# A change to a kernel

A Trainium2 kernel in raw Bass. Each change is traced through the code before it is run; then its result is given, and at the end why.

## The inputs

From the reference program:

~~~python
D_MODEL = 1024
BATCH = 1
SEQ = 256
DEPTH = 1
DEC_BATCH = 8
DEC_SEQ = 4
PAST_LEN = 2048
PAGE_SIZE = 128
N_META = 16
D_MIX = D_MODEL
D_A = 3 * D_MIX // 8
D_B = D_MIX // 4
D_C = D_MIX - D_A - D_B
N_BLK_A = 8
BLK_A = D_A // N_BLK_A
CONV_A = 4
RG_C = 8.0
CONV_B = 31
N_HEADS_C = 4
DV_C = D_C // N_HEADS_C
DK_C = DV_C // 2
D_QK_C = N_HEADS_C * DK_C
GATE_RANK = 16
GATE_TAU = 16.0
CHUNK_C = 64
D_IN = 2 * D_A + 2 * D_B + 2 * D_QK_C + 2 * D_C + GATE_RANK
N_EXPERTS = 32
TOP_K = 4
D_FF = D_MODEL
SWIGLU_LIMIT = 7.0
SWIGLU_ALPHA = 1.702
MOE_BLOCK = 128
DEEPNORM_ALPHA = (2 * DEPTH) ** 0.25
DEEPNORM_BETA = (8 * DEPTH) ** -0.25
LN_EPS = 1e-5
kernel_name = "hymba_rglru_conformer_gla_moe_step"
~~~

The reference program's inputs, by name, type and shape:

~~~text
x_prompt: float32 [1, 256, 1024]
x_sample: float32 [8, 4, 1024]
state_conv_a: float32 [1, 8, 3, 384]
state_rglru: float32 [1, 8, 384]
state_conv_b: float32 [1, 8, 30, 256]
state_gla: float32 [1, 8, 4, 48, 96]
meta_tokens: float32 [16, 1024]
ln0_g: float32 [1024]
ln0_b: float32 [1024]
w_in: float32 [1, 1024, 2448]
conv_a_w: float32 [1, 4, 384]
conv_a_b: float32 [1, 384]
w_rg: float32 [1, 8, 48, 48]
b_rg: float32 [1, 384]
w_ig: float32 [1, 8, 48, 48]
b_ig: float32 [1, 384]
lru_lambda: float32 [1, 384]
conv_b_w: float32 [1, 31, 256]
conv_b_b: float32 [1, 256]
ln_b_g: float32 [1, 256]
ln_b_b: float32 [1, 256]
w_gate2: float32 [1, 16, 192]
b_gate: float32 [1, 192]
gla_norm_g: float32 [1, 96]
w_out: float32 [1, 1024, 1024]
ln1_g: float32 [1, 1024]
ln1_b: float32 [1, 1024]
router_w: float32 [1, 1024, 32]
router_b: float32 [1, 32]
moe_w1: float32 [1, 32, 1024, 2048]
moe_b1: float32 [1, 32, 2048]
moe_w2: float32 [1, 32, 1024, 1024]
moe_b2: float32 [1, 32, 1024]
ln2_g: float32 [1, 1024]
ln2_b: float32 [1, 1024]
~~~

## The kernel

This version passes the check below. Parts that the changes do not touch are left out, as marked.

~~~python
from contextlib import ExitStack
import concourse.bass as bass
from concourse import mybir
from concourse.alu_op_type import AluOpType as ALU
F32 = mybir.dt.float32
I32 = mybir.dt.int32
U32 = mybir.dt.uint32
ACT = mybir.ActivationFunctionType
AX = mybir.AxisListType
P = 128
D = 1024
KT = D // P
SEQ, META = 256, 16
NSEQ, DSEQ = 8, 4
SAMP = NSEQ * DSEQ
TOUT = SEQ + SAMP
TALL = TOUT + META
T2 = SAMP + META
DA, DB, DC = 384, 256, 384
MA, MB, MC = DA // P, DB // P, DC // P
# ... lines 21 to 26 left out
NE, TOPK = 32, 4
DF = 1024
# ... lines 29 to 42 left out
SLOT = 2048
CAP = 64
PASSES = -(-TOUT // CAP)
PAIRS = NE // 2
TILES = (2, 0, 1)
# ... lines 48 to 55 stand in the diff
class Steps:
    def __init__(self, eng, own):
        self.eng, self.own, self.count, self.last = eng, own, {}, None
    def do(self, ins, sem=None):
        if isinstance(sem, tuple):
            ins.then_inc(sem[0], 1)
            self.last = sem
            return
        sem = self.own if sem is None else sem
        ins.then_inc(sem, 1)
        self.count[id(sem)] = self.count.get(id(sem), 0) + 1
        self.last = (sem, self.count[id(sem)])
    def settle(self):
        self.eng.wait_ge(*self.last)
    def then(self, ins, sem=None):
        self.do(ins, sem)
        self.settle()
def build_kernel(nc, x_prompt, x_sample, state_conv_a, state_rglru, state_conv_b, state_gla, meta_tokens, ln0_g, ln0_b,
# ... lines 74 to 77 left out
    with ExitStack() as ctx:
        def sb(name, shape, dt=F32):
            return ctx.enter_context(nc.sbuf_tensor(name, shape, dt))
        def sem(name):
            return ctx.enter_context(nc.semaphore(name))
        W_MEM = 44200
        ring = sb("ring", [P, W_MEM])
        xt = sb("xt", [P, 3, D])
        lnbc = sb("lnbc", [P, 2, D])
        hT = sb("hT", [P, KT, TALL])
        ident = sb("ident", [P, P])
        ones = sb("ones", [P, P])
        upper = sb("upper", [P, P])
# ... lines 91 to 97 left out
        wr = sb("wr", [P, KT, NE])
        rb = sb("rb", [P, NE])
        io32 = sb("io32", [P, NE])
        io64 = sb("io64", [P, CAP])
        iraw = sb("iraw", [P, CAP], I32)
# ... lines 103 to 119 left out
        yT = part("mixer", KT, TOUT)
        colA = part("mixer", MA, 40)
        colB = part("mixer", MB, 34)
        lncol = part("mixer", 16)
        wbd_flat = part("mixer", 2 * MA * DA)
        wbd = wbd_flat.rearrange("p (g k c) -> p g k c", g=2, k=MA)
        o_sb = wbd_flat[:, 0:MC * DC].rearrange("p (t c) -> p t c", t=3)
        r_sb = wbd_flat[:, MC * DC:(MC + 2) * DC].rearrange("p (t c) -> p t c", t=2)
        tsq = part("mixer", MA, TALL)
        tsq_flat = tsq.rearrange("p a b -> p (a b)")
        cneg = part("mixer", 4, MA)
        uP = part("mixer", MB, WB - 1 + META + SEQ)
        uS = part("mixer", MB, NSEQ, WB - 1 + DSEQ)
# ... lines 133 to 182 left out
        xc = in_ring(MA, TALL)
        ra = in_ring(MA, TALL)
        iu = in_ring(MA, TALL)
# ... lines 186 to 188 left out
        placed = {name: (c0, n) for name, c0, n in blocks}
        win, spans, off = {}, [], 0
        for name in ("qk", "vr", "ga", "vbgb", "xa", "z"):
            n = placed[name][1]
            spans.append((off, off + KT * n, last_job[name]))
            win[name] = ring[:, off:off + KT * n].rearrange("p (k n) -> p k n", n=n)
            off += KT * n
# ... lines 196 to 201 left out
        xT = hT.rearrange("p a b -> p (a b)")[:, 0:2 * KT * 2 * CAP].rearrange("p (q k c) -> p q k c", q=2, k=KT)
        pick = part("moe", 3, 2 * CAP)
        put = part("moe", 3, 2 * CAP)
# ... lines 205 to 210 left out
        b1_sb = part("moe", 2 * DF)
        bsel = part("moe", 2, CAP)
        posm = part("moe", 3, PASSES * NE + 2)
        gates = part("moe", 3, NE)
# ... lines 215 to 218 left out
        i8f = part("moe", 3, TOPK)
        e4 = part("moe", 3, TOPK)
        sm = part("moe", 3, 4)
        oh = part("moe", 3, TOPK * NE)
        ohg = part("moe", 3, TOPK * NE)
        M = part("moe", 3, NE)
        nmx = part("moe", 4)
        bank = [ctx.enter_context(nc.psum_tensor(f"bank{n}", [P, 512], F32)) for n in range(8)]
# ... lines 227 to 241 left out
        w_used = sem("w_used")
# ... lines 243 to 253 left out
        a_ready, h_ready = sem("a_ready"), sem("h_ready")
        uc_ready, sq_ready, dn_ready, yb_ready = sem("uc_ready"), sem("sq_ready"), sem("dn_ready"), sem("yb_ready")
        rg_ready, S0_decayed = sem("rg_ready"), sem("S0_decayed")
        vm_ready, ya_ready, o_ready = sem("vm_ready"), sem("ya_ready"), sem("o_ready")
        outcols_ready = sem("outcols_ready")
# ... lines 259 to 265 stand in the diff
        pick_ready, bsel_ready, put_ready = sem("pick_ready"), sem("bsel_ready"), sem("put_ready")
        gather_full, xT_ready = sem("gather_full"), sem("xT_ready")
        g1_ready, l1_ready, t_done = sem("g1_ready"), sem("l1_ready"), sem("t_done")
        sg_ready, act_ready = sem("sg_ready"), sem("act_ready")
        actT_full, actT_ready = sem("actT_full"), sem("actT_ready")
        putT_full, putT_ready = sem("putT_full"), sem("putT_ready")
        out_ready = sem("out_ready")
        comb_full, y_added = sem("comb_full"), sem("y_added")
        ln2_stats, y_hat = sem("ln2_stats"), sem("y_hat")
        y_done = [sem(f"y_done{t}") for t in range(3)]
        def filled(eng, job):
            eng.wait_ge(bank_full, J[job] + 1)
        def copied(eng, job):
            eng.wait_ge(bank_read[J[job] % 8], J[job] // 8 + 1)
        def bk(job):
            return bank[J[job] % 8]
        def read_of(job):
            return bank_read[J[job] % 8], J[job] // 8 + 1
        block = ctx.enter_context(nc.Block())
        rows = [P, P, SAMP]
        rows0 = [P, P, T2]
        cols = [(0, P), (P, 2 * P), (2 * P, 2 * P + SAMP)]
# ... lines 288 to 295 left out
        def _(sp):
# ... lines 297 to 302 left out
            def load_win(name):
                c0, n = placed[name]
                sp.dma_start(win[name], w_in[0, :, c0:c0 + n].rearrange("(k p) n -> p k n", p=P)).then_inc(ld_win[name], 16)
# ... lines 306 to 309 left out
            for n, a in enumerate((conv_a_b, b_rg, b_ig, lru_lambda)):
# ... lines 311 to 315 left out
            for n, a in enumerate((conv_b_b, ln_b_g, ln_b_b)):
# ... lines 317 to 321 left out
            sp.dma_start(lnbc[:, 0, :], ln0_g.rearrange("(a c) -> a c", a=1).to_broadcast([P, D])).then_inc(ld_ln, 16)
            sp.dma_start(lnbc[:, 1, :], ln0_b.rearrange("(a c) -> a c", a=1).to_broadcast([P, D])).then_inc(ld_ln, 16)
            sp.dma_start(wr[:, :, :], router_w[0].rearrange("(k p) e -> p k e", p=P)).then_inc(ld_router, 16)
            sp.dma_start(rb[:, :], router_b.to_broadcast([P, NE])).then_inc(ld_router, 16)
# ... lines 326 to 333 left out
            sp.wait_ge(ya_ready, MA)
# ... lines 335 to 339 left out
            sp.dma_start(lnbc[:, 0, :], ln1_g.to_broadcast([P, D])).then_inc(ld_ln, 16)
            sp.dma_start(lnbc[:, 1, :], ln1_b.to_broadcast([P, D])).then_inc(ld_ln, 16)
            filled(sp, "P11")
# ... lines 343 to 347 left out
            sp.dma_start(b1_sb[0:NE, :], moe_b1[0]).then_inc(ld_moe, 16)
# ... lines 349 to 353 left out
            sp.dma_start(lnbc[:, 0, :], ln2_g.to_broadcast([P, D])).then_inc(ld_ln, 16)
            sp.dma_start(lnbc[:, 1, :], ln2_b.to_broadcast([P, D])).then_inc(ld_ln, 16)
# ... lines 356 to 366 left out
                        dst = ring[:, s * SLOT:(s + 1) * SLOT]
                        if c >= 8:
                            dst = dst.rearrange("p (t c) -> p t c", t=2)
                        sp.wait_ge(w_used, PIECES * n + k - SLOTS + 1)
                        sp.dma_start(dst, src).then_inc(w_full[s], 16)
# ... lines 372 to 378 stand in the diff
                    with sp.Fori(0, NE // GROUP) as g:
                        load_group(GROUP * g, NE * r + GROUP * g)
            for t in TILES:
                sp.wait_ge(y_done[t], 1)
                dst = y_prompt[0, t * P:(t + 1) * P, :] if t < 2 else y_sample.rearrange("b t c -> (b t) c")
                sp.dma_start(dst, Y[0:rows[t], t, :]).then_inc(out_stored, 16)
# ... lines 385 to 387 left out
        def _(pool):
# ... lines 389 to 391 left out
            st.do(pool.memset(ones[:, :], 1.0))
# ... lines 393 to 407 left out
            for g, w in enumerate((w_rg, w_ig)):
# ... lines 409 to 419 left out
            pool.dma_start(gnorm[:, :], gla_norm_g[0:1, :].to_broadcast([P, DV])).then_inc(ld_gnorm, 16)
# ... lines 421 to 423 left out
            st.do(pool.memset(upper[:, :], 1.0))
            st.do(pool.memset(smask[:, :], 1.0))
            st.then(pool.memset(sseq[:, :], 1.0))
            st.do(pool.affine_select(out=upper[:, :], in_=upper[:, :], compare_op=ALU.is_ge, fill=0.0, base=0,
# ... lines 428 to 440 left out
            st.then(pool.iota(iraw[:, 0:CAP], pattern=[[1, CAP]], base=0, channel_multiplier=0))
            st.do(pool.tensor_copy(io64[:, :], iraw[:, 0:CAP]), moe_consts)
# ... lines 443 to 446 left out
            for t in range(3):
                pool.wait_ge(xhat_ready, t + 1)
                for half in ("X%da" % t, "X%db" % t) if t < 2 else ("X2",):
                    filled(pool, half)
                n = rows0[t]
                st.then(pool.tensor_tensor(xt[0:n, t, :], xt[0:n, t, :], lnbc[0:n, 0, :], ALU.mult))
                st.do(pool.tensor_tensor(xt[0:n, t, :], xt[0:n, t, :], lnbc[0:n, 1, :], ALU.add), h0_ready)
            copied(pool, "SA")
# ... lines 455 to 524 left out
        def _(act):
# ... lines 526 to 569 left out
            for m in range(MA):
# ... lines 571 to 574 left out
                st.do(act.activation(xaS[:, m, :, WA - 1:], b[:, SEQ:TOUT].rearrange("p (s t) -> p s t", t=DSEQ), ACT.Copy),
                      read_of(f"XA{m}"))
            act.wait_ge(G_ready, 1)
            it = 1.0 / TAU
            def exps(e, sign, biased, bias0, whole):
                for p in range(2):
                    for n, (c0, c1) in enumerate(biased):
                        st.do(act.activation(e[:, p, c0:c1], G[:, p, c0:c1], ACT.Exp, bias=gcol[:, p, bias0 + n:bias0 + n + 1],
# ... lines 583 to 585 left out
            exps(E[0], 1.0, cols[0:2], 0, (SEQ, TOUT, None))
            exps(E[1], -1.0, cols[0:2], 2, (SEQ, TOUT, None))
# ... lines 588 to 592 left out
            exps(E[1], -1.0, cols[0:2] + [(TOUT, TALL)], 4, (SEQ, TOUT, gl[:, :, SEQ:TOUT]))
            for m in range(MB):
                filled(act, f"GB{m}")
                st.do(act.activation(sgb[:, m, :], bk(f"GB{m}")[:, 0:TALL], ACT.Sigmoid), read_of(f"GB{m}"))
            filled(act, "VR2")
            st.do(act.activation(v_sb[0:T2, 2, :], bk("VR2")[0:T2, 0:DC], ACT.Copy))
            st.do(act.activation(r2[0:SAMP, :], bk("VR2")[64:64 + SAMP, 0:DC], ACT.Silu), read_of("VR2"))
            filled(act, "V0")
            st.do(act.activation(v_sb[:, 0, :], bk("V0")[:, 0:DC], ACT.Copy), read_of("V0"))
            for g, dst in (("RG", ra), ("IG", iu)):
                for m in range(MA):
                    filled(act, f"{g}{m}")
                    c = 5 if g == "RG" else 6
                    st.do(act.activation(dst[:, m, :], bk(f"{g}{m}")[:, 0:TALL], ACT.Sigmoid, bias=colA[:, m, c:c + 1]),
                          read_of(f"{g}{m}"))
            filled(act, "V1")
            st.do(act.activation(v_sb[:, 1, :], bk("V1")[:, 0:DC], ACT.Copy), read_of("V1"))
            act.wait_ge(lam_ready, 1)
            st.settle()
            for m in range(MA):
                st.do(act.activation(tsq[:, m, :], ra[:, m, :], ACT.Tanh, scale=cneg[:, 1, m:m + 1]))
            st.settle()
            for m in range(MA):
# ... lines 616 to 618 left out
            def gelu(m):
                filled(act, f"GA{m}")
                st.do(act.activation(yT[:, m, :], bk(f"GA{m}")[:, 0:TOUT], ACT.Gelu_apprx_tanh), read_of(f"GA{m}"))
            def transposed_o(t):
                filled(act, f"YC{t}")
                st.do(act.activation(yT[:, MA + MB:, cols[t][0]:cols[t][1]],
                                     bk(f"YC{t}")[:, 0:MC * P].rearrange("p (k c) -> p k c", c=P)[:, :, 0:rows[t]], ACT.Copy),
                      read_of(f"YC{t}"))
            for m in range(MA):
                gelu(m)
            for t in range(2):
                filled(act, f"R{t}")
                st.do(act.activation(r_sb[0:rows[t], t, :], bk(f"R{t}")[0:rows[t], 0:DC], ACT.Silu), read_of(f"R{t}"))
            filled(act, "O2q")
            for o in range(2):
                st.do(act.activation(o_sb[0:SAMP, 2, :].rearrange("p (a b e) -> p a b e", b=2, e=DV)[:, :, o, :],
                                     bk("O2q")[o * SAMP:(o + 1) * SAMP, 0:2 * DV].rearrange("p (a e) -> p a e", a=2), ACT.Copy),
                      read_of("O2q") if o else None)
            for job, dst, n, w in (("OA", packOA, 36, DA), ("OB", packOB, 62, DB)):
                filled(act, job)
                st.do(act.activation(dst, bk(job)[0:n, 0:w], ACT.Copy), read_of(job))
            copied(act, "MU")
# ... lines 641 to 643 left out
            copied(act, "VAR")
            st.do(act.activation(brst[:, :], brst[:, :], ACT.Sqrt), b_root)
            transposed_o(2)
            transposed_o(0)
            act.wait_ge(dn_ready, 1)
# ... lines 649 to 658 stand in the diff
                st.do(act.activation(hT[:, k0:k0 + nk, cols[t][0]:cols[t][1]],
                                     bk(job)[:, 0:nk * w].rearrange("p (k c) -> p k c", c=w), ACT.Copy), read_of(job))
            def exp_top(n, t):
                act.wait_ge(top_ready, n + 1)
                st.do(act.activation(e4[:, t, :], v8[:, t, 0:TOPK], ACT.Exp, bias=sm[:, t, 0:1]), top_exp)
            root(2, 0, 1)
            transposed_h("H2", 2, 0, 8)
            root(0, 1, 1)
            transposed_h("H0a", 0, 0, 4)
            transposed_h("H0b", 0, 4, 4)
            root(1, 2, 1)
            transposed_h("H1a", 1, 0, 4)
# ... lines 671 to 677 stand in the diff
            act.activation(putT[0:NE, 0:2 * P], bank[3][0:NE, 0:2 * P], ACT.Copy).then_inc(out_ready, 1)
            act.activation(putT[0:NE, 2 * P:3 * P], bank[3][0:NE, 2 * P:3 * P], ACT.Copy).then_inc(putT_ready, 1)
            with act.Fori(0, n_pass) as r:
                with act.Fori(0, NE // GROUP) as g:
                    for q in range(2):
                        pi = r * PAIRS + 2 * g + q
                        for j in range(2):
                            n = 2 * pi + j
# ... lines 686 to 688 left out
                            act.activation(actT[:, :, :], bank[3][:, :].rearrange("p (k c) -> p k c", c=P), ACT.Copy
                                           ).then_inc(actT_ready, 1)
                            if j == 1:
                                act.wait_ge(putT_full, pi + 2)
                                act.activation(putT[:, :], bank[3][:, 0:3 * P], ACT.Copy).then_inc(putT_ready, 1)
                            act.wait_ge(w_used, PIECES * n + PIECES)
                            for h in range(2):
                                act.activation(eout[64 * j:64 * j + 64, h, :], bank[4][64 * h:64 * h + 64, :], ACT.Copy
                                               ).then_inc(out_ready, 1)
# ... lines 698 to 704 left out
        def _(dve):
            st = Steps(dve, dve_step)
            def row_stats(src, t, n, signal):
                for c in range(2):
                    st.do(dve.bn_stats(stat[0:n, t, c, :], src[0:n, t, c * 512:(c + 1) * 512]))
                st.settle()
                st.then(dve.bn_aggr(mv[0:n, t, :], stat[0:n, t, :, :].rearrange("p a b -> p (a b)")))
                st.do(dve.tensor_scalar(rst[0:n, t, 0:1], mv[0:n, t, 1:2], EPS, None, ALU.add), var_ready)
                dve.wait_ge(std_ready, st.count[id(var_ready)])
                st.then(dve.reciprocal(rst[0:n, t, 0:1], rst[0:n, t, 0:1]))
                st.do(dve.scalar_tensor_tensor(rst[0:n, t, 1:2], mv[0:n, t, 0:1], -1.0, rst[0:n, t, 0:1], ALU.mult, ALU.mult),
                      signal)
            def layer_norm(src, t, n, signal):
                for c in range(2):
                    st.do(dve.bn_stats(stat[0:n, t, c, :], src[0:n, t, c * 512:(c + 1) * 512]))
                st.settle()
                st.then(dve.bn_aggr(mv[0:n, t, :], stat[0:n, t, :, :].rearrange("p a b -> p (a b)")))
                st.do(dve.tensor_scalar(rst[0:n, t, 0:1], mv[0:n, t, 1:2], EPS, None, ALU.add), var_ready)
# ... lines 723 to 725 left out
                st.then(dve.reciprocal(rst[0:n, t, 0:1], rst[0:n, t, 0:1]))
                st.do(dve.scalar_tensor_tensor(src[0:n, t, :], src[0:n, t, :], rst[0:n, t, 0:1], lnbc[0:n, 1, :],
                                               ALU.mult, ALU.add), signal)
# ... lines 729 to 733 left out
            st.then(dve.tensor_copy(lncol[:, :], bk("LNC")[:, 0:16]), read_of("LNC"))
            def scaled(job, t, k0, nk, w):
                filled(dve, job)
                c0 = cols[t][0]
                for k in range(nk):
                    st.do(dve.tensor_scalar(hT[:, k0 + k, c0:c0 + w], bk(job)[:, k * w:(k + 1) * w],
                                            lncol[:, k0 + k:k0 + k + 1], lncol[:, 8 + k0 + k:9 + k0 + k], ALU.mult, ALU.add),
                          read_of(job) if k == nk - 1 else None)
# ... lines 742 to 745 left out
            st.then(dve.tensor_copy(colA[:, :, :], bk("SA")[:, 0:MA * 40].rearrange("p (m c) -> p m c", m=MA)), read_of("SA"))
            filled(dve, "SB")
            st.then(dve.tensor_copy(colB[:, :, :], bk("SB")[:, 0:MB * 34].rearrange("p (m c) -> p m c", m=MB)), read_of("SB"))
            lam = colA[:, :, 7]
            st.then(dve.tensor_scalar(cneg[:, 3, :], lam, -1.0, 0.0, ALU.mult, ALU.max))
            st.do(dve.scalar_tensor_tensor(cneg[:, 2, :], cneg[:, 3, :], 2.0, lam, ALU.mult, ALU.add), lam_in)
# ... lines 752 to 841 left out
            dve.wait_ge(a_ready, MA)
# ... lines 843 to 886 left out
                    st.do(dve.tensor_tensor(o_sb[0:n, c, :], o_sb[0:n, c, :], bk("O2s")[0:n, 0:DC], ALU.add), read_of("O2s"))
# ... lines 888 to 914 left out
            for m in range(MA):
                copied(dve, f"GA{m}")
                st.do(dve.tensor_tensor(yT[:, m, :], yT[:, m, :], xc[:, m, META:], ALU.mult), ya_ready)
            st.settle()
# ... lines 919 to 925 left out
            state_out("ST0", 0)
# ... lines 927 to 930 left out
            st.settle()
            mean_squares(0)
            filled(dve, "MU")
            for m in range(MB):
                st.do(dve.scalar_tensor_tensor(uc[:, m, :], bk("MU")[:, 0:TOUT], -1.0 / DB, uc[:, m, :], ALU.mult, ALU.add),
                      read_of("MU") if m else None)
            mean_squares(2)
            mean_squares(1)
            st.then(dve.tensor_scalar(rsq[:, :, :], rsq[:, :, :], 1.0 / DV, EPS, ALU.mult, ALU.add), o_root_in)
            filled(dve, "VAR")
            st.do(dve.tensor_scalar(brst[:, :], bk("VAR")[:, 0:TOUT], 1.0 / DB, EPS, ALU.mult, ALU.add), read_of("VAR"))
            dve.wait_ge(o_root, 1)
            st.then(dve.reciprocal(rsq[:, :, :], rsq[:, :, :]))
# ... lines 944 to 947 left out
            st.then(dve.reciprocal(brst[:, :], brst[:, :]))
            st.do(dve.tensor_tensor(uc[:, :, :], uc[:, :, :], brst[:, :].unsqueeze(1).to_broadcast([P, MB, TOUT]), ALU.mult),
                  dn_ready)
            finish_outputs(1)
            state_out("ST1", 1)
# ... lines 953 to 955 left out
            def ln1(i, t):
                n = rows[t]
                dve.wait_ge(h0_ready, t + 1)
                if t == 2:
                    copied(dve, "P2")
                    st.do(dve.scalar_tensor_tensor(xt[0:n, t, :], xt[0:n, t, :], ALPHA, p2[0:n, :], ALU.mult, ALU.add))
                else:
                    for c in range(2):
                        job, w = f"P{t}{c}", slice(c * 512, (c + 1) * 512)
                        filled(dve, job)
                        st.do(dve.scalar_tensor_tensor(xt[0:n, t, w], xt[0:n, t, w], ALPHA, bk(job)[0:n, :], ALU.mult, ALU.add),
                              read_of(job))
                st.settle()
                dve.wait_ge(ld_ln, 64)
                layer_norm(xt, t, n, h1_ready)
            def top(t):
                n = rows[t]
                filled(dve, f"LG{t}")
                st.then(dve.tensor_tensor(lg[0:n, t, :], bk(f"LG{t}")[0:n, 0:NE], rb[0:n, :], ALU.add), read_of(f"LG{t}"))
                st.then(dve.max(v8[:, t, :], lg[:, t, :]))
                st.do(dve.tensor_scalar(sm[:, t, 0:1], v8[:, t, 0:1], -1.0, None, ALU.mult), top_ready)
                st.then(dve.max_index(i8u[:, t, :], v8[:, t, :], lg[:, t, :]))
                st.then(dve.tensor_copy(i8f[:, t, :], i8u[:, t, 0:TOPK]))
                st.then(dve.tensor_tensor(oh[:, t, :].rearrange("p (k e) -> p k e", e=NE),
                                          io32[:, :].unsqueeze(1).to_broadcast([P, TOPK, NE]),
                                          i8f[:, t, :].unsqueeze(2).to_broadcast([P, TOPK, NE]), ALU.is_equal))
                st.then(dve.tensor_reduce(M[:, t, :], oh[:, t, :].rearrange("p (k e) -> p e k", e=NE), AX.X, ALU.add))
                st.do(dve.tensor_scalar(M[:, t, :], M[:, t, :], valid[:, t:t + 1], None, ALU.mult), mask_ready)
            ln1(0, 2)
            dve.wait_ge(moe_cleared, 4)
            dve.wait_ge(moe_consts, 5)
            dve.wait_ge(ld_router, 32)
            top(2)
            ln1(1, 0)
# ... lines 990 to 1013 stand in the diff
                dve.wait_ge(comb_full, n_before + q + 1)
# ... lines 1015 to 1044 stand in the diff
                            dve.wait_ge(w_used, PIECES * n + KT)
                            dve.tensor_scalar(g1[:, :], bank[0][:, :], LIMIT, None, ALU.min).then_inc(g1_ready, 1)
                            dve.tensor_scalar(l1[:, :], bank[1][:, :], LIMIT, -LIMIT, ALU.min, ALU.max).then_inc(l1_ready, 1)
                            dve.wait_ge(l1_ready, n + 1)
                            dve.scalar_tensor_tensor(l1[:, :], l1[:, :], 1.0, g1[:, :], ALU.add, ALU.mult).then_inc(t_done, 1)
# ... lines 1050 to 1052 left out
                            make_bsel(e + 1, 1 - j)
                            for t in range(3):
                                ins = dve.tensor_scalar(put[:, t, j * CAP:(j + 1) * CAP], io64[:, :], posm[:, t, bass.ds(n, 1)],
                                                        gates[:, t, bass.ds(e, 1)], ALU.is_equal, ALU.mult)
                            ins.then_inc(put_ready, 1)
# ... lines 1058 to 1065 stand in the diff
                    add_pair(2 * i + c, n_pass * (6 * PAIRS))
                dve.wait_ge(y_added, n_pass * (6 * PAIRS) + 2 * i + 2)
                if t == 2:
                    row_stats(Y, t, rows[t], ln2_stats)
                else:
                    layer_norm(Y, t, rows[t], y_done[t])
        @block.tensor
        def _(pe):
            def job(name, emit):
                n = J[name]
                assert n == job.n, name
                job.n += 1
                if n >= 8:
                    copied(pe, JOBS[n - 8])
                emit(bk(name)).then_inc(bank_full, 1)
            job.n = 0
            def chain(out, pairs):
                for n, (a, b) in enumerate(pairs):
                    ins = pe.matmul(out, a, b, start=n == 0, stop=n == len(pairs) - 1)
                return ins
            def transposes(parts):
                for out, src, k in parts:
# ... lines 1088 to 1101 left out
            for name in ("X0a", "X0b", "X1a", "X1b", "X2"):
                copied(pe, name)
            def project(name, block_, c, w, n):
                job(name, lambda b: chain(b[0:w, 0:n], [(win[block_][:, k, c:c + w], hT[:, k, 0:n]) for k in range(KT)]))
            def project_heads(name, c, n):
                def emit(b):
                    for k in range(KT):
                        for q in range(2):
                            cc = c + q * DK
                            ins = pe.matmul(b[64 * q:64 * q + 64, 0:n], win["qk"][:, k, cc:cc + 64], hT[:, k, 0:n],
                                            start=k == 0, stop=k == KT - 1)
                    return ins
                job(name, emit)
            def project_rows(name, t, c):
                c0 = cols[t][0]
                n = rows[t]
                job(name, lambda b: chain(b[0:n, 0:DC], [(hT[:, k, c0:c0 + n], win["vr"][:, k, c:c + DC]) for k in range(KT)]))
# ... lines 1119 to 1122 left out
            copied(pe, "Z")
            pe.wait_ge(ld_gate, 16 * 5)
            for p in range(2):
                def emit(b, p=p):
                    for q in range(2):
                        c = (2 * p + q) * DK
                        ins = pe.matmul(b[64 * q:64 * q + 64, 0:TALL], wg2[0:RANK, c:c + 64], zT[0:RANK, :], start=True, stop=True)
                    return ins
                job(f"G{p}", emit)
# ... lines 1132 to 1135 left out
            job("SA", lambda b: transposes([(b[:, m * 40:(m + 1) * 40], packA[:, m * P:(m + 1) * P], 40) for m in range(MA)]))
            pe.wait_ge(ld_packB, 16 * 4)
            job("SB", lambda b: transposes([(b[:, m * 34:(m + 1) * 34], packB[:, m * P:(m + 1) * P], 34) for m in range(MB)]))
            pe.wait_ge(ld_packS, 16)
            job("SS", lambda b: transposes([(b[:, (2 * a + m) * 120:(2 * a + m + 1) * 120], packS[:, a, m * P:(m + 1) * P], 120)
                                            for a in range(2) for m in range(MB)]))
# ... lines 1142 to 1157 left out
            pe.wait_ge(xc_ready, MA)
# ... lines 1159 to 1172 left out
            def scores_jobs(c):
                c0, c1 = cols[c]
                n = rows[c]
                for o, par in enumerate("eo"):
                    def emit(b):
                        for p in range(2):
                            r = slice(64 * o, 64 * o + DK)
                            ins = pe.matmul(b[0:n, p * n:(p + 1) * n], kc[r, p, c0:c1], qc[r, p, c0:c1], start=True, stop=True)
                        return ins
                    job(f"SC{c}{par}", emit)
            def outputs_jobs(c):
                c0, c1 = cols[c]
                n = rows[c]
                copied(pe, f"SC{c}e")
                copied(pe, f"SC{c}o")
                if c == 2:
# ... lines 1189 to 1199 left out
                    job("O2q", emit_q)
                    job("O2s", emit_s)
                    return
                for o, par in enumerate("eo"):
                    def emit(b):
                        for p in range(2):
                            h, r = 2 * p + o, slice(64 * o, 64 * o + DK)
                            out = b[0:n, p * DV:(p + 1) * DV]
                            pe.matmul(out, sc[:, h, :], v_sb[0:n, c, h * DV:(h + 1) * DV], start=True, stop=False)
                            ins = pe.matmul(out, q_sb[r, p, c0:c1], Sp[r, p, :], start=False, stop=True)
                        return ins
                    job(f"O{c}{par}", emit)
            def state_job(name, c, r0, r1):
                copied(pe, f"KT{c}")
                def emit(b):
                    for h in range(NH):
                        base, p = head(h)
                        ins = pe.matmul(b[base:base + 64, p * DV:(p + 1) * DV], kT_sb[r0:r1, c, p, base:base + 64],
                                        v_sb[r0:r1, c, h * DV:(h + 1) * DV], start=True, stop=True)
                    return ins
                job(name, emit)
            def sample_state_jobs(p):
                pe.wait_ge(vm_ready, p + 1)
                for a in range(2):
                    def emit(b):
                        for q in range(2):
                            ins = pe.matmul(b[64 * q:64 * q + 64, 0:4 * DV], kT_sb[0:SAMP, 2, p, 64 * q:64 * q + 64],
                                            vm[0:SAMP, q, 4 * a:4 * a + 4, :], start=True, stop=True)
                        return ins
                    job(f"W{p}{a}", emit)
            def y_c_job(t, n_ready):
                pe.wait_ge(o_ready, n_ready)
                n = rows[t]
# ... lines 1233 to 1237 left out
            copied(pe, "VR2")
# ... lines 1239 to 1242 left out
            copied(pe, "V0")
            copied(pe, "STM")
            outputs_jobs(0)
            keys_job(1)
            state_job("ST0", 0, 0, P)
# ... lines 1248 to 1250 left out
            copied(pe, "V1")
            copied(pe, "ST0")
            outputs_jobs(1)
            state_job("ST1", 1, 0, P)
            pe.wait_ge(outcols_ready, 2)
            job("OA", lambda b: transposes([(b[0:36, m * P:(m + 1) * P], oaT[:, m, :], P) for m in range(MA)]))
# ... lines 1257 to 1281 stand in the diff
                    job(f"P{t}{c}", lambda b: chain(b[:, :], [(yT[:, k, cols[t][0]:cols[t][1]], wout[:, k, c * 512:(c + 1) * 512])
                                                              for k in range(KT)]))
            def h_job(name, t, k0, nk, n_ready):
                pe.wait_ge(h1_ready, n_ready)
                w = rows[t]
# ... lines 1287 to 1296 stand in the diff
            logits_job(2, "H2")
            p_jobs(1)
            h_job("H0a", 0, 0, 4, 2)
            h_job("H0b", 0, 4, 4, 2)
            logits_job(0, "H0a", "H0b")
            h_job("H1a", 1, 0, 4, 3)
# ... lines 1303 to 1339 stand in the diff
                    uses = (r * (NE // GROUP) + g) * (GROUP * PIECES // SLOTS)
                    for q in range(2):
                        pi = r * PAIRS + 2 * g + q
                        for j in range(2):
                            n = 2 * pi + j
                            def slot_of(c):
# ... lines 1346 to 1360 stand in the diff
                                        c = at_ + (2 * b + h) * 512
                                        ins = pe.matmul(bank[b][64 * h:64 * h + 64, :], xT[:, q, k, j * CAP:(j + 1) * CAP],
# ... lines 1363 to 1372 stand in the diff
                            ins.then_inc(actT_full, 1)
                            pe.wait_ge(actT_ready, n + 1)
                            if j == 1:
                                pe.wait_ge(put_ready, n + 1)
                                for t in range(3):
                                    ins = pe.transpose(bank[3][:, t * P:(t + 1) * P], put[:, t, :], ident[:, :])
                                ins.then_inc(putT_full, 1)
                                pe.wait_ge(out_ready, 2 * n + 1)
                            for k in range(KT):
                                if k % 2 == 0:
                                    at_ = slot_of(8 + k // 2)
                                for h in range(2):
                                    c = at_ + k % 2 * D + h * 512
                                    a = actT[:, k % 4, (k // 4) * CAP:(k // 4 + 1) * CAP]
                                    ins = pe.matmul(bank[4][64 * h:64 * h + 64, :], a, ring[:, c:c + 512],
# ... lines 1388 to 1394 stand in the diff
        "moe_b1", "moe_w2", "moe_b2", "ln2_g", "ln2_b"]
_OUTS = [(1, SEQ, D), (NSEQ, DSEQ, D), (1, 1, WA - 1, DA), (1, 1, DA), (1, 1, WB - 1, DB), (1, 1, NH, DK, DV),
         (1, NSEQ, WA - 1, DA), (1, NSEQ, DA), (1, NSEQ, WB - 1, DB), (1, NSEQ, NH, DK, DV)]
def kernel(**inputs):
    import numpy as _np
# ... lines 1400 to 1407 left out
    for i, shape in enumerate(_OUTS):
# ... lines 1409 to 1412 left out
~~~

## The check

Each version is built for the chip and then run in the instruction-level simulator with its race detector on. The run must end, and the outputs must be finite and agree with the reference within bounds. A version can fail by a data race, a semaphore race, a deadlock, NaN or inf, wrong values, a read of memory that it has not written, or a refusal by the build. The simulator fills memory that was never written with NaN and refuses most reads of bytes that still belong to an earlier tile. The race detector takes semaphore waits and drains, with what follows from them, as order. Queue order serves between TensorE's matmuls and transposes, except in the row-tile case below; on another engine it does not order a compute instruction's write after an earlier compute instruction's read, whatever the distance. It also counts as data races, when nothing orders them, two engines on one PSUM bank and 32-partition quadrant, reads included; two matmuls from different row tiles of one tiling mode into one bank and quadrant; and two Pool instructions in which different Q7 cores both read or both write the same 16 partitions, the cores being counted from each operand's start partition. A wait on an engine's compute instruction covers its earlier compute instructions. Most reads of SBUF or PSUM bytes last written under another tensor's name are refused, padding included.

## Change 1, to the kernel above

~~~diff
--- before.py
+++ after.py
@@ -48,8 +48,8 @@
 JOBS = ["LNC", "X0a", "X0b", "X1a", "X1b", "X2", "Z", "Q0", "G0", "G1", "Q1", "K0", "K1", "SA", "SB", "SS",
         "XA0", "XA1", "XA2", "GB0", "VB0", "GB1", "VB1", "VR2", "V0", "RG0", "RG1", "RG2", "IG0", "IG1", "IG2",
         "V1", "GA0", "GA1", "GA2", "KT2", "SC2e", "SC2o", "R0", "STM", "KT0", "SC0e", "SC0o", "R1", "O0e", "O0o",
-        "KT1", "ST0", "SC1e", "SC1o", "O2q", "O2s", "O1e", "O1o", "ST1", "OA", "OB", "MU", "VAR", "YC2", "YC0",
-        "W00", "W01", "W10", "W11", "P2", "YC1", "P00", "P01", "H2", "LG2", "P10", "P11", "H0a", "H0b", "LG0",
+        "KT1", "ST0", "SC1e", "SC1o", "O2q", "O2s", "O1e", "O1o", "ST1", "OA", "OB", "MU", "W00", "W01", "VAR", "YC2",
+        "YC0", "P2", "YC1", "W10", "W11", "P00", "P01", "H2", "LG2", "P10", "P11", "H0a", "H0b", "LG0",
         "H1a", "H1b", "LG1", "POS"]
 J = {name: n for n, name in enumerate(JOBS)}
 ST_OUT = 1 + 2 * NH + 4 + 1 + NSEQ
@@ -259,7 +259,7 @@
         h1_ready = sem("h1_ready")
         top_ready, top_exp = sem("top_ready"), sem("top_exp")
         mask_ready, routed, y_started = sem("mask_ready"), sem("routed"), sem("y_started")
-        gates_ready = sem("gates_ready")
+        gates_ready, counts_full = sem("gates_ready"), sem("counts_full")
         moe_consts, moe_cleared, ix_ready = sem("moe_consts"), sem("moe_cleared"), sem("ix_ready")
         ld_router = sem("ld_router")
         st_out, out_stored = sem("st_out"), sem("out_stored")
@@ -372,7 +372,7 @@
             load_group(0, 0, SLOTS)
             with sp.Fori(1, NE // GROUP) as g:
                 load_group(GROUP * g, GROUP * g)
-            sp.wait_ge(routed, 2)
+            sp.wait_ge(routed, 1)
             n_pass = sp.value_load(npass[0:1, 0:1], min_val=1, max_val=PASSES)
             with sp.If(n_pass > 1):
                 with sp.Fori(1, n_pass) as r:
@@ -649,10 +649,11 @@
             for m in range(MB):
                 st.do(act.activation(yT[:, MA + m, :], uc[:, m, :], ACT.Silu, scale=colB[:, m, WB + 1:WB + 2],
                                      bias=colB[:, m, WB + 2:WB + 3]), yb_ready)
+            transposed_o(1)
             filled(act, "P2")
+            filled(act, "W11")
             st.do(act.activation(p2[0:SAMP, 0:512], bk("P2")[0:SAMP, :], ACT.Copy))
             st.do(act.activation(p2[0:SAMP, 512:D], bk("P2")[64:64 + SAMP, :], ACT.Copy), read_of("P2"))
-            transposed_o(1)
             def transposed_h(job, t, k0, nk):
                 filled(act, job)
                 w = rows[t]
@@ -671,7 +672,7 @@
             transposed_h("H1b", 1, 4, 4)
             for n, t in enumerate(TILES):
                 exp_top(n, t)
-            act.wait_ge(routed, 2)
+            act.wait_ge(routed, 1)
             n_pass = act.value_load(npass[0:1, 0:1], min_val=1, max_val=PASSES)
             act.wait_ge(putT_full, 1)
             act.wait_ge(moe_cleared, 5)
@@ -990,24 +991,15 @@
             ln1(2, 1)
             top(0)
             top(1)
-            filled(dve, "POS")
-            st.then(dve.tensor_tensor(M[:, :, :], bk("POS")[:, 0:3 * NE].rearrange("p (t e) -> p t e", e=NE), M[:, :, :],
-                                      ALU.mult))
-            st.do(dve.reduce_max(nmx[:, 0:1], bk("POS")[:, 3 * NE:4 * NE], AX.X), read_of("POS"))
-            for r in range(PASSES):
-                st.do(dve.tensor_scalar(posm[:, :, r * NE:(r + 1) * NE], M[:, :, :], -1.0 - CAP * r, None, ALU.add),
-                      routed if r == PASSES - 1 else None)
-            st.settle()
             def make_pick(m):
                 for j in range(2):
                     for t in range(3):
                         ins = dve.tensor_scalar(pick[:, t, j * CAP:(j + 1) * CAP], io64[:, :], posm[:, t, bass.ds(m + j, 1)], None,
                                                 ALU.is_equal)
                 ins.then_inc(pick_ready, 1)
-            def batch_out(parity):
-                for b in range(2):
-                    dve.tensor_copy(xT[:, parity, 4 * b:4 * b + 4, :], bank[(2, 5)[b]][:, :].rearrange("p (k c) -> p k c", c=2 * CAP)
-                                    ).then_inc(xT_ready, 1)
+            def batch_out(parity, b):
+                dve.tensor_copy(xT[:, parity, 4 * b:4 * b + 4, :], bank[(2, 5)[b]][:, :].rearrange("p (k c) -> p k c", c=2 * CAP)
+                                ).then_inc(xT_ready, 1)
             def add_pair(q, n_before):
                 t, c = TILES[q // 2], q % 2
                 dst = Y[0:rows[t], t, c * 512:(c + 1) * 512]
@@ -1015,30 +1007,41 @@
                 dve.tensor_tensor(dst, dst, bank[6 + q % 2][0:rows[t], :], ALU.add).then_inc(y_added, 1)
             def make_bsel(e, j):
                 dve.tensor_scalar(bsel[:, j, :], ones[:, 0:CAP], selx[:, bass.ds(e, 1)], None, ALU.mult).then_inc(bsel_ready, 1)
-            make_pick(0)
+            dve.wait_ge(top_exp, 3)
+            st.then(dve.tensor_reduce(sm[:, :, 1], e4[:, :, :], AX.X, ALU.add))
+            st.then(dve.reciprocal(sm[:, :, 2], sm[:, :, 1]))
+            st.then(dve.tensor_tensor(e4[:, :, :], e4[:, :, :], sm[:, :, 2:3].to_broadcast([P, 3, TOPK]), ALU.mult))
+            st.then(dve.tensor_tensor(ohg.rearrange("p t (k e) -> p (t k) e", e=NE), oh.rearrange("p t (k e) -> p (t k) e", e=NE),
+                                      e4.rearrange("p t k -> p (t k)").unsqueeze(2).to_broadcast([P, 3 * TOPK, NE]), ALU.mult))
+            st.do(dve.tensor_reduce(gates[:, :, :], ohg.rearrange("p t (k e) -> p t e k", e=NE), AX.X, ALU.add), gates_ready)
             make_bsel(0, 0)
+            filled(dve, "POS")
+            st.settle()
+            place = ohg[:, 0, 0:3 * NE].rearrange("p (t e) -> p t e", e=NE)
+            st.then(dve.tensor_tensor(place, bk("POS")[:, 0:3 * NE].rearrange("p (t e) -> p t e", e=NE), M[:, :, :], ALU.mult))
+            for r in range(PASSES):
+                st.do(dve.tensor_scalar(posm[:, :, r * NE:(r + 1) * NE], place, -1.0 - CAP * r, None, ALU.add))
+                if r == 0:
+                    st.settle()
+                    make_pick(0)
+            dve.wait_ge(counts_full, 1)
+            st.then(dve.reduce_max(nmx[:, 0:1], bank[4][:, 0:NE], AX.X))
             for r in range(1, PASSES):
                 st.do(dve.tensor_scalar(npass_f[:, r:r + 1], nmx[:, 0:1], float(CAP * r), None, ALU.is_gt))
             st.settle()
             st.then(dve.tensor_reduce(npass_f[:, 0:1], npass_f[:, 1:PASSES], AX.X, ALU.add))
             st.then(dve.tensor_scalar(npass_f[:, 0:1], npass_f[:, 0:1], 1.0, None, ALU.add))
             st.then(dve.tensor_copy(npass[:, :], npass_f[:, 0:1]), routed)
-            dve.wait_ge(top_exp, 3)
-            st.then(dve.tensor_reduce(sm[:, :, 1], e4[:, :, :], AX.X, ALU.add))
-            st.then(dve.reciprocal(sm[:, :, 2], sm[:, :, 1]))
-            st.then(dve.tensor_tensor(e4[:, :, :], e4[:, :, :], sm[:, :, 2:3].to_broadcast([P, 3, TOPK]), ALU.mult))
-            st.then(dve.tensor_tensor(ohg.rearrange("p t (k e) -> p (t k) e", e=NE), oh.rearrange("p t (k e) -> p (t k) e", e=NE),
-                                      e4.rearrange("p t k -> p (t k)").unsqueeze(2).to_broadcast([P, 3 * TOPK, NE]), ALU.mult))
-            st.then(dve.tensor_reduce(gates[:, :, :], ohg.rearrange("p t (k e) -> p t e k", e=NE), AX.X, ALU.add), gates_ready)
-            dve.wait_ge(gather_full, 1)
-            batch_out(0)
+            for b in range(2):
+                dve.wait_ge(gather_full, b + 1)
+                batch_out(0, b)
             dve.wait_ge(y_started, 1)
             n_pass = dve.value_load(npass[0:1, 0:1], min_val=1, max_val=PASSES)
             with dve.Fori(0, n_pass) as r:
                 with dve.Fori(0, NE // GROUP) as g:
                     for q in range(2):
                         pi = r * PAIRS + 2 * g + q
-                        dve.wait_ge(gather_full, pi + 1)
+                        dve.wait_ge(gather_full, 2 * pi + 2)
                         make_pick(2 * pi + 2)
                         for j in range(2):
                             n, e = 2 * pi + j, GROUP * g + 2 * q + j
@@ -1058,8 +1061,8 @@
                             if j == 0:
                                 for c in range(6):
                                     add_pair(c, 6 * pi)
-                        dve.wait_ge(gather_full, pi + 2)
-                        batch_out(1 - q)
+                            dve.wait_ge(gather_full, 2 * pi + 3 + j)
+                            batch_out(1 - q, j)
             dve.wait_ge(ld_ln, 96)
             for i, t in enumerate(TILES):
                 for c in range(2):
@@ -1257,25 +1260,27 @@
             job("OB", lambda b: transposes([(b[0:62, m * P:(m + 1) * P], obT[:, m, :], P) for m in range(MB)]))
             pe.wait_ge(uc_ready, 1)
             job("MU", lambda b: chain(b[:, 0:TOUT], [(ones[:, :], uc[:, m, :]) for m in range(MB)]))
+            sample_state_jobs(0)
             pe.wait_ge(sq_ready, 1)
             job("VAR", lambda b: chain(b[:, 0:TOUT], [(ones[:, :], sgb[:, m, 0:TOUT]) for m in range(MB)]))
             y_c_job(2, 1)
             y_c_job(0, 2)
-            sample_state_jobs(0)
-            sample_state_jobs(1)
             pe.wait_ge(ya_ready, MA)
-            pe.wait_ge(yb_ready, MB)
             pe.wait_ge(ld_wout[0], 16)
             pe.wait_ge(ld_wout[1], 16)
             copied(pe, "YC2")
             def emit_p2(b):
-                for k in range(KT):
+                order = [k for k in range(KT) if not MA <= k < MA + MB] + list(range(MA, MA + MB))
+                for i, k in enumerate(order):
+                    if k == MA:
+                        pe.wait_ge(yb_ready, MB)
                     for c in range(2):
                         ins = pe.matmul(b[64 * c:64 * c + SAMP, :], yT[:, k, SEQ:TOUT], wout[:, k, c * 512:(c + 1) * 512],
-                                        start=k == 0, stop=k == KT - 1)
+                                        start=i == 0, stop=i == KT - 1)
                 return ins
             job("P2", emit_p2)
             y_c_job(1, 3)
+            sample_state_jobs(1)
             def p_jobs(t):
                 copied(pe, f"YC{t}")
                 for c in range(2):
@@ -1287,10 +1292,14 @@
                 job(name, lambda b: transposes([(b[:, k * w:(k + 1) * w], xt[0:w, t, (k0 + k) * P:(k0 + k + 1) * P], w)
                                                 for k in range(nk)]))
             def logits_job(t, *parts):
-                for name in parts:
-                    copied(pe, name)
-                job(f"LG{t}", lambda b: chain(b[0:rows[t], 0:NE], [(hT[:, k, cols[t][0]:cols[t][1]], wr[:, k, :])
-                                                                   for k in range(KT)]))
+                def emit(b):
+                    for k in range(KT):
+                        if k % (KT // len(parts)) == 0:
+                            copied(pe, parts[k * len(parts) // KT])
+                        ins = pe.matmul(b[0:rows[t], 0:NE], hT[:, k, cols[t][0]:cols[t][1]], wr[:, k, :],
+                                        start=k == 0, stop=k == KT - 1)
+                    return ins
+                job(f"LG{t}", emit)
             p_jobs(0)
             pe.wait_ge(ld_router, 32)
             h_job("H2", 2, 0, 8, 1)
@@ -1303,37 +1312,48 @@
             h_job("H1b", 1, 4, 4, 3)
             logits_job(1, "H1a", "H1b")
             def places(b):
-                for t in range(3):
-                    chain(b[:, t * NE:(t + 1) * NE], [(ones[:, :], M[:, u, :]) for u in range(t)] + [(upper[:, :], M[:, t, :])])
-                return chain(b[:, 3 * NE:4 * NE], [(ones[:, :], M[:, u, :]) for u in range(3)])
-            pe.wait_ge(mask_ready, 3)
+                for i, t in enumerate(TILES):
+                    for u in TILES[:i]:
+                        pe.matmul(b[:, t * NE:(t + 1) * NE], ones[:, :], M[:, u, :], start=u == TILES[0], stop=False)
+                    pe.wait_ge(mask_ready, i + 1)
+                    ins = pe.matmul(b[:, t * NE:(t + 1) * NE], upper[:, :], M[:, t, :], start=i == 0, stop=True)
+                return ins
             job("POS", places)
             assert job.n == len(JOBS)
-            for name in JOBS[-8:]:
+            for name in JOBS[-8:-1]:
                 copied(pe, name)
+            for t in range(3):
+                ins = pe.matmul(bank[4][:, 0:NE], ones[:, :], M[:, t, :], start=t == 0, stop=t == 2)
+            ins.then_inc(counts_full, 1)
             pe.wait_ge(ld_moe, 32)
-            def gather():
-                for k in range(KT):
+            def gather(half):
+                for k in range(4 * half, 4 * half + 4):
                     out = bank[(2, 5)[k // 4]][:, (k % 4) * 2 * CAP:(k % 4 + 1) * 2 * CAP]
                     for t in range(3):
                         ins = pe.matmul(out, xt[:, t, k * P:(k + 1) * P], pick[:, t, :], start=t == 0, stop=t == 2)
                 ins.then_inc(gather_full, 1)
-            def combine(pi):
-                pe.wait_ge(putT_ready, pi + 1)
-                pe.wait_ge(out_ready, 4 * pi + 1)
-                for c in range(6):
+            def combine(pi, c0, c1):
+                for c in range(c0, c1):
                     t, h = TILES[c // 2], c % 2
                     if c >= 2:
                         pe.wait_ge(y_added, 6 * pi + c - 1)
                     pe.matmul(bank[6 + c % 2][0:rows[t], :], putT[:, t * P:t * P + rows[t]], eout[:, h, :],
                               start=True, stop=True).then_inc(comb_full, 1)
-            pe.wait_ge(pick_ready, 1)
-            gather()
+            def biases(j):
+                for b in range(2):
+                    for h in range(2):
+                        c = (2 * b + h) * 512
+                        pe.matmul(bank[b][64 * h:64 * h + 64, :], bsel[:, j, :], b1_sb[:, c:c + 512], start=True, stop=False)
             pe.wait_ge(gates_ready, 1)
             for t in range(3):
                 ins = pe.transpose(bank[3][0:NE, t * P:(t + 1) * P], gates[:, t, :], ident[:, :])
             ins.then_inc(putT_full, 1)
-            pe.wait_ge(routed, 2)
+            pe.wait_ge(bsel_ready, 1)
+            biases(0)
+            pe.wait_ge(pick_ready, 1)
+            gather(0)
+            gather(1)
+            pe.wait_ge(routed, 1)
             n_pass = pe.value_load(npass[0:1, 0:1], min_val=1, max_val=PASSES)
             with pe.Fori(0, n_pass) as r:
                 with pe.Fori(0, NE // GROUP) as g:
@@ -1346,15 +1366,9 @@
                                 k = (2 * q + j) * PIECES + c
                                 pe.wait_ge(w_full[k % SLOTS], 16 * (uses + k // SLOTS + 1))
                                 return k % SLOTS * SLOT
-                            pe.wait_ge(bsel_ready, n + 1)
-                            for b in range(2):
-                                for h in range(2):
-                                    c = (2 * b + h) * 512
-                                    pe.matmul(bank[b][64 * h:64 * h + 64, :], bsel[:, j, :], b1_sb[:, c:c + 512],
-                                              start=True, stop=False)
-                            if j == 0:
-                                pe.wait_ge(xT_ready, 2 * pi + 2)
                             for k in range(KT):
+                                if j == 0 and k % 4 == 0:
+                                    pe.wait_ge(xT_ready, 2 * pi + 1 + k // 4)
                                 at_ = slot_of(k)
                                 for b in range(2):
                                     for h in range(2):
@@ -1363,10 +1377,11 @@
                                                         ring[:, c:c + 512], start=False, stop=k == KT - 1)
                                 ins.then_inc(w_used, 1)
                             if j == 0:
-                                combine(pi)
+                                pe.wait_ge(putT_ready, pi + 1)
+                                pe.wait_ge(out_ready, 4 * pi + 1)
+                                combine(pi, 0, 4)
                             else:
-                                pe.wait_ge(pick_ready, pi + 2)
-                                gather()
+                                gather(1)
                             pe.wait_ge(act_ready, n + 1)
                             for k in range(4):
                                 ins = pe.transpose(bank[3][:, k * P:(k + 1) * P], l1[:, k * P:(k + 1) * P], ident[:, :])
@@ -1388,7 +1403,15 @@
                                                     start=k == 0, stop=k == KT - 1)
                                 if k % 2 == 1:
                                     ins.then_inc(w_used, 1)
-            combine(n_pass * PAIRS)
+                            if j == 0:
+                                combine(pi, 4, 6)
+                                pe.wait_ge(pick_ready, pi + 2)
+                                gather(0)
+                            pe.wait_ge(bsel_ready, n + 2)
+                            biases(1 - j)
+            pe.wait_ge(putT_ready, n_pass * PAIRS + 1)
+            pe.wait_ge(out_ready, n_pass * (4 * PAIRS) + 1)
+            combine(n_pass * PAIRS, 0, 6)
 _INS = ["x_prompt", "x_sample", "state_conv_a", "state_rglru", "state_conv_b", "state_gla", "meta_tokens", "ln0_g", "ln0_b",
         "w_in", "conv_a_w", "conv_a_b", "w_rg", "b_rg", "w_ig", "b_ig", "lru_lambda", "conv_b_w", "conv_b_b", "ln_b_g",
         "ln_b_b", "w_gate2", "b_gate", "gla_norm_g", "w_out", "ln1_g", "ln1_b", "router_w", "router_b", "moe_w1",
~~~

### Trace

1. The hunks, in order.
 - JOBS: W00/W01 move before VAR, P2/YC1 before W10/W11. Job numbers and banks shift.
 - Semaphores: `counts_full` added; `routed` now counts to 1 (SP, ACT, PE waits).
 - ACT: `transposed_o(1)` goes before the p2 copies, with a new `filled(act, "W11")`.
 - DVE routing: softmax and gates come before POS; `place` lives in `ohg`; the maximum is read from bank 4; `make_pick(0)` is earlier.
 - DVE loop: `batch_out(parity, b)` is split in halves, with waits on `gather_full` 2 per pair.
 - PE prologue: W jobs, `emit_p2` order, logits waits, `places` order.
 - PE experts: counts into bank 4; gather split in halves; `combine(pi, c0, c1)` split 0-4 and 4-6; biases moved to the end of the previous expert.

2. Job numbering. MU is 57, W00 58, W01 59, VAR 60, YC2 61, YC0 62, P2 63, YC1 64, W10 65, W11 66, P00 67, P01 68, H2 69, LG2 70, P10 71, P11 72, H0a 73, H0b 74, LG0 75, H1a 76, H1b 77, LG1 78, POS 79. PE emits MU, W00, W01, VAR, YC2, YC0, P2, YC1, W10, W11, then `p_jobs(0)`, H2, LG2 and so on, so `assert n == job.n` holds on these lines. ACT needs W11 before p2, and PE reaches W11 without needing p2. W11 needs W00 (58) read; that reader and the `vm_ready` producer are in lines left out, so nothing is concluded there.

3. `emit_p2`: order 0,1,2,5,6,7,3,4; `i == 0` starts and `i == 7` stops, and the `yb_ready` wait falls at k=3. ACT raises `yb_ready` before it waits for P2. No cycle appears.

4. Logits: one part gives a wait at k=0; two parts give waits at k=0 and k=4, naming the half holding those columns of hT. This closes.

5. `places` writes bank 7. For i=0, t=2 uses `upper` alone with start. For i=1, t=0 uses `ones`·M[2] with start, then `upper`·M[0]. For i=2, t=1 uses M[2] with start, M[0], then `upper`·M[1]. Could a later start wipe an earlier group? The Trainium skill, on PSUM, says the first flag clears the written bits of the bank but not its data, and each earlier group is complete by then. Values stay. `top(2)`, `top(0)`, `top(1)` raise `mask_ready` in the same order as TILES, so `mask_ready, i + 1` fits. The new slot order is still unique per expert.

6. Is bank 7 freed, with POS no longer in `JOBS[-8:-1]`? Its next PE write is combine c=1, behind `pe.wait_ge(routed, 1)`; `routed` follows the DVE read of POS. Counts go to bank 4 (H1a's, copied); DVE reads it before `routed`, and PE does not write bank 4 again until after that wait.

7. DVE routing. `place` overwrites `ohg[:, 0, 0:96]`; the last reader, the gates reduction, raises `gates_ready`, and `st.settle()` waits for exactly that, since `make_bsel` bypasses `st`. M is no longer changed in place, so the count matmuls can read it concurrently. `make_pick(0)` follows a settle on the first posm block; the remaining blocks are covered by the later settle.

8. Start-up cycle? PE waits `gates_ready`, `bsel_ready` 1, `pick_ready` 1; DVE raises all three before waiting on `counts_full`, and PE raises that before those waits. `gather_full` reaches 2, and `xT_ready` 2. No deadlock.

9. Gather counts. For pi=0: DVE waits for 2, makes the next pick; PE runs `gather(0)` at the end of j=0 (count 3) and `gather(1)` in j=1 (count 4). DVE waits 3 then 4. For pi=5 the waits are 12, 13, 14. Banks 2 and 5 are rewritten only after PE's waits `2 * pi + 1 + k // 4` show both halves were read. The last extra gather uses posm's two spare columns.

10. Biases: at the end of expert n, PE writes banks 0 and 1. DVE's g1 and l1 reads precede `t_done`, and PE has waited `act_ready, n + 1`; the line raising that is left out, but PE transposes the final l1 on its strength. `bsel_ready, n + 2` is met by the initial one plus one per expert. `bsel[1-j]` was last read for expert n-1, earlier on PE than DVE's `w_used` wait in expert n. This closes.

11. The split combine. It reads `putT` and `eout[:, h, :]`, all 128 rows, one buffer without parity. At pair pi it consumes what is in `eout` from before this pair. Who overwrites it next? ACT, in the same pair at j=0:
 `act.wait_ge(w_used, PIECES * n + PIECES)` then `act.activation(eout[64 * j:64 * j + 64, h, :], bank[4]...)`.
 The old order placed all six combine matmuls before the second-layer matmuls, so `w_used` covered them.

12. First trip, n=0, pi=0, j=0. Expert n raises `w_used` 8 times in the first layer and 4 times in the second (k=1,3,5,7), 12 in all. DVE's `PIECES * n + KT` and weight pieces 8 to 11 in `slot_of(8 + k // 2)` agree with PIECES of 12. PE then does `combine(pi, 0, 4)`, actT transposes, and the 16 second-layer matmuls; the one at k=7, h=1 takes `w_used` to 12. Only after it comes `combine(pi, 4, 6)`, reading `eout` for c=4 (h=0) and c=5 (h=1). ACT is released at 12 and writes `eout[0:64, 0, :]` and `eout[0:64, 1, :]`.

13. Is there another order between these? ACT between its wait and the copies has none. Could an unseen wait earlier in ACT's expert body give one? Before it, ACT must produce `actT_ready` n+1, which PE awaits before the second layer, hence before `combine(pi, 4, 6)`; such a wait would deadlock instead. PE's side has only `y_added` 6·pi+3 and 6·pi+4, which hold PE back and so widen the window: DVE must add pairs 2 and 3 first. Nothing orders PE's read before ACT's write.

14. Middle trip, n=2, pi=1, j=0: ACT is released at 36, PE's combine for c=4,5 again reads old rows 0:64. The pattern recurs in every pair. At j=1 ACT writes rows 64:128 after PE has passed the late combine, so those rows are safe. The final combine waits `out_ready`, and is sound.

15. Forecast: the routing, gather and bias rearrangements hold on the printed lines. The unordered pair is `eout[0:64]`, written by ACT after `w_used` 12 while `combine(pi, 4, 6)` on PE still has to read it. Wrong sums for tile 1 could follow from the same overlap, but the race detector meets the missing order in the first expert. A data race is expected.

Verdict before the run: it fails with a data race (chance of passing: 4 in 100).

### Result

The version failed with a data race.

~~~text
RaceCondition: Single-core race (core 0)
WRITE(ring) without proper synchronization with prior op READ(ring) which is PE instruction #537, but this WRITE is only synchronized with PE instructions through #536.
Prior Instruction I-3276 :  PE Matmult wait:S[y_added]>=R[PE_tmp_3273] out=[dt.float32@bank6_set:[[512, 128], [1, 512]]] in=[dt.float32@ring_set+36992:[[44200, 128], [1, 512]], dt.float32@ring_set+36736:[[44200, 128], [1, 128]]] start_tensor_calc=True stop_tensor_calc=True tile_size=(128, 128) tile_position=(0, 0)  update:S[comb_full]++1
Current Instruction I-1400 : ACT Activation wait:S[w_used]>=R[Activation_tmp_1397] out=[dt.float32@ring_set+36992:[[44200, 64], [1, 512]]] in=[dt.float32@bank4_set:[[512, 64], [1, 512]], 0, 1, 0] func=ActivationFunctionType.Copy  update:S[out_ready]++1
~~~

## Trying a fix

Steps 12 and 13 found it: PE #537 is the `bank6` matmul of `combine(pi, 4, 6)`, c=4; ACT's 64-row write at `ring`+36992 is `eout[0:64, 0, :]`, released by `w_used` through #536. ACT must also await `comb_full` 6·pi+6, which keeps the split.

~~~diff
--- before.py
+++ after.py
@@ -694,4 +694,6 @@
                                 act.activation(putT[:, :], bank[3][:, 0:3 * P], ACT.Copy).then_inc(putT_ready, 1)
                             act.wait_ge(w_used, PIECES * n + PIECES)
+                            if j == 0:
+                                act.wait_ge(comb_full, 6 * pi + 6)
                             for h in range(2):
                                 act.activation(eout[64 * j:64 * j + 64, h, :], bank[4][64 * h:64 * h + 64, :], ACT.Copy
~~~

Count 6·pi+6 is raised by c=5, the last late combine, so both `eout` halves are read before ACT writes. No cycle appears: PE's late combine needs `y_added` from DVE's `add_pair`, which waits only on `comb_full`, and ACT's `actT_ready` comes earlier. At j=1 the late combine is already behind `w_used`. The residual risk is a second fault in later experts or in left-out lines, hidden because the first run stopped here. Chance of passing: 88 in 100.

The patched version passed the check.

The run confirms that, with the wait on `comb_full`, the check finds no race and no further fault; the patched version was not run on a chip. The patch cures the fault and keeps the split. It gives up the overlap of ACT's j=0 copies with the late combine, the h=0 copy waiting even for c=5, which reads only h=1. A wait for 6·pi+5+h inside the `h` loop would be closer.

## Why change 1 failed

The deciding rule is the check's: a wait on an engine's compute instruction covers its earlier compute instructions, not later ones. Before the change, all six combines preceded the second layer, so ACT's wait on `w_used` covered them as well.

A chip could be harmed: PE can sit in the `y_added` wait while ACT overwrites its operand, giving wrong sums for tile 1 (not run).

The trace in hindsight. Steps 11 to 13 decided it, and the message confirms their pair. One remark in step 9 is too broad: the last extra gather uses posm's two spare columns only when `n_pass` equals `PASSES`, and otherwise it uses the first two columns of the next pass. Step 13 dealt with left-out ACT lines by argument: a wait there before `actT_ready` would deadlock. Steps 2 and 10 also touched left-out lines; step 10 inferred that `act_ready` follows the final l1. The patched version passing settles, for the simulator, the doubts over job order, gather counts, biases and bank 4. Step 14's claim that the race recurs in later pairs was not run.

To carry over. When part of a consumer's compute reads is moved later on its engine, check that each itself raises, or still precedes, an increment by a compute instruction or an explicit drain of that engine on which the next writer of the operand waits, directly or through another engine; a wait on an unrelated counter such as `w_used` may have been the only protection.
